# A change to a kernel

A Trainium2 kernel in raw Bass. Each change is traced through the code before it is run; then its result is given, and at the end why.

## The inputs

From the reference program:

~~~python
D_MODEL = 2048
BATCH = 1
SEQ = 256
DEPTH = 1
DEC_BATCH = 8
DEC_SEQ = 4
PAST_LEN = 256
PAGE_SIZE = 128
RW_HEADS = 16
RW_HEAD = 64
RW_WIDTH = RW_HEADS * RW_HEAD
D_DECAY_LORA = 96
D_AAA_LORA = 96
D_GATE_LORA = 128
RW_COLS = 3 * RW_WIDTH + D_DECAY_LORA + D_AAA_LORA + D_GATE_LORA
GN_EPS = 64e-5
ATT_HEADS = 8
KV_HEADS = 2
HEAD_DIM = 128
ATT_WIDTH = ATT_HEADS * HEAD_DIM
KV_WIDTH = KV_HEADS * HEAD_DIM
IDX_HEADS = 16
IDX_DIM = 64
IDX_W_SCALE = (IDX_HEADS * IDX_DIM) ** -0.5
TOPK_MAX = 256
Q_BLOCK = 128
ROPE_THETA = 10000.0
ATT_COLS = ATT_WIDTH + 2 * KV_WIDTH + IDX_HEADS * IDX_DIM + IDX_DIM + IDX_HEADS
GATE_COLS = 2 * D_MODEL
IN_COLS = RW_COLS + ATT_COLS + GATE_COLS
D_FF = 5632
CONV_W = 3
RMS_EPS = 1e-6
kernel_name = "rwkv7_dsa_gated_hybrid_step"
~~~

The reference program's inputs, by name, type and shape:

~~~text
x_prompt: float32 [1, 256, 2048]
x_sample: float32 [8, 4, 2048]
cache_k: float32 [1, 20, 128, 2, 128]
cache_v: float32 [1, 20, 128, 2, 128]
cache_kidx: float32 [1, 20, 128, 64]
state_wkv: float32 [1, 8, 16, 64, 64]
state_shift: float32 [1, 8, 3392]
state_conv: float32 [1, 8, 2, 5632]
page_table: int32 [8, 2]
norm1: float32 [1, 2048]
w_in: float32 [1, 2048, 10128]
rw_mu: float32 [1, 3392]
rw_w0: float32 [1, 1024]
rw_w2: float32 [1, 96, 1024]
rw_a0: float32 [1, 1024]
rw_a2: float32 [1, 96, 1024]
rw_g2: float32 [1, 128, 1024]
rw_k_k: float32 [1, 1024]
rw_k_a: float32 [1, 1024]
rw_r_k: float32 [1, 1024]
rw_lnx_w: float32 [1, 1024]
rw_lnx_b: float32 [1, 1024]
p_rw: float32 [1, 1024, 2048]
p_att: float32 [1, 1024, 2048]
w_o: float32 [1, 2048, 2048]
norm2: float32 [1, 2048]
w_up: float32 [1, 2048, 11264]
conv_w: float32 [1, 3, 5632]
conv_b: float32 [1, 5632]
w_down: float32 [1, 5632, 2048]
norm_f: float32 [2048]
~~~

## The kernel

This version passes the check below. Parts that the changes do not touch are left out, as marked.

~~~python
from contextlib import ExitStack
import numpy as np
import concourse.bass as bass
from concourse import mybir
F32 = mybir.dt.float32
F32R = mybir.dt.float32r
I32 = mybir.dt.int32
ALU = mybir.AluOpType
ACT = mybir.ActivationFunctionType
AX = mybir.AxisListType
P = 128
D_MODEL = 2048
SEQ = 256
DB, DS = 8, 4
NS = DB * DS
N = SEQ + NS
PAST = 256
PAGE = 128
# ... lines 19 to 21 left out
RW_COLS = 3 * RW_WIDTH + LORA_W + LORA_A + LORA_G
GN_EPS = 64e-5
AH, KVH, HDIM = 8, 2, 128
IH, ID = 16, 64
IDX_SCALE = (IH * ID) ** -0.5
TOPK_P = min(256, SEQ // 4)
TOPK_S = min(256, (PAST + DS) // 4)
ROPE_THETA = 10000.0
D_FF = 5632
RMS_EPS = 1e-6
DECAY_SCALE = -float(np.exp(-0.5))
KT = D_MODEL // P
FT = D_FF // P
RW_T = 27
ATT_T = 21
PAIRS = RW_WIDTH // P
E = 1 + SEQ + DB * (1 + DS)
# ... lines 39 to 44 stand in the diff
KEYS_S = PAST + DS
N_POOL = 20
BIGNEG = -1e30
MARK = -3e38
DK = 11
DU = FT // DK
GE = 2 + SEQ + DB * (2 + DS)
CE = GE - 2
U_IN = 0
U_GATE = U_IN + RW_T + ATT_T
U_P = U_GATE + 2 * KT
U_O = U_P + KT
U_UP = U_O + KT
U_DOWN = U_UP + 2 * FT
def constants():
# ... lines 60 to 96 left out
    for m in range(P):
        base, r = m // 64 * 64, m % 64
# ... lines 99 to 105 left out
    for name, half in (("head", HDIM // 2), ("idx", ID // 2)):
# ... lines 107 to 118 left out
    for half in range(2):
# ... lines 120 to 125 left out
    att = np.concatenate([np.asarray(v, np.float32) for v in a.values()], 1)
    ata, o = {}, 0
    for kx, v in a.items():
        ata[kx] = (o, v.shape[1])
        o += v.shape[1]
# ... lines 131 to 139 stand in the diff
        self.eng, self.sem, self.n, self.base = eng, sem, 0, 0
    def mark(self, ins):
        ins.then_inc(self.sem, 1)
        self.n += 1
    def sync(self):
        self.eng.wait_ge(self.sem, self.base + self.n)
    def done(self, ins):
        self.mark(ins)
        self.sync()
    def repeat(self, count, per, body, first=0):
# ... lines 150 to 154 left out
        self.base, self.n = start + (count - first) * per, 0
def rows_of(x):
    return x.rearrange("o p f -> (o p) f")
def step(x):
    return x.rearrange("p o f -> p (o f)")
def samples(x, width):
    return x.rearrange("p (b f) -> p b f", f=width)[:, :, width - DS:width]
def by_request(x):
    return x.rearrange("p (b t) -> p b t", t=DS)
def spread(x, axis, shape):
    return x.unsqueeze(axis).broadcast_to(shape)
def build(nc, a, o):
# ... lines 167 to 171 left out
        def take(name, shape, dt=F32):
# ... lines 173 to 184 left out
    PTAB = m("page_table", [1, 2 * DB], I32)
# ... lines 186 to 189 left out
    XN = m("x_split", [P, 2, KT, N], F32R)
# ... lines 191 to 196 left out
    COLS = m("cols", [P, RW_T + ATT_T, E])
    AC = m("att_consts", [P, ATT_C.shape[1]])
    SHP = m("shift_prev", [P, RW_T, DB])
    SHO = m("shift_out", [P, RW_T, 1 + DB])
# ... lines 201 to 203 left out
    KIC = m("ki_cache", [P, DB, PAST])
    BIASP = m("bias_prompt", [P, 2, SEQ])
    BIASS = m("bias_sample", [NS, KEYS_S])
    VNEW = m("v_new", [DS, 4, KVH * HDIM])
    QIS = m("qi_sample", [P, DB, 8, DS])
    WM = m("w_mix", [P, 4, NS])
    WI = m("w_idx", [P, 2, IH])
    M8 = m("max8", [P, 8])
    ST8 = m("softmax_stats", [P, 16])
    QZ = m("q_grouped", [P, KVH, 4, AH, DS])
    sel_at = m.at
    ACC = m("scores", [P, 2, SEQ])
    ACS = m("scores_s", [NS, KEYS_S])
    RELU = m("relu", [P, 2, 2 * SEQ + 16])
    m = region(sel_at)
    PROB = m("prob", [P, 4 * SEQ])
    PRT = m("prob_t", [P, 2 * 4 * P])
    VTOK = m("v_tok", [P, 2, KVH * HDIM])
# ... lines 222 to 294 left out
    def acst(name, rows=P):
        off, w = ATT_AT[name]
        return AC[0:rows, off:off + w]
    ident, mean_ones, head_ones = cst("ident"), cst("mean_ones"), cst("head_ones")
# ... lines 299 to 305 left out
    with ExitStack() as ctx:
        BK = [ctx.enter_context(nc.psum_tensor(f"bank{i}", [P, 512], F32)) for i in range(8)]
        sems = {}
        def sem(name):
            if name not in sems:
                sems[name] = ctx.enter_context(nc.semaphore(name))
            return sems[name]
        block = ctx.enter_context(nc.Block())
# ... lines 314 to 322 stand in the diff
        @block.sync
        def _(sp):
            sp.dma_start(XRAW[:], a["x"]).then_inc(sem("x_in"), 16)
            sp.dma_start(MC[:], a["main_c"]).then_inc(sem("main_c_in"), 16)
            sp.dma_start(NORMS[:], a["norms"]).then_inc(sem("norms_in"), 16)
            def load(n, slot, src, kt=KT):
                if not isinstance(n, int) or n >= 2:
                    sp.wait_ge(sem("w_split"), n - 1)
                dst = WRAW[:, slot, 0:kt, :].rearrange("p k c -> p (k c)")
                sp.dma_start(dst, src).then_inc(sem(f"w_in{slot}"), 16)
            def section(name, u0, count, per, kt=KT):
                src = a[name].rearrange("(g j) p f -> g j p f", j=per)
# ... lines 335 to 340 left out
                with sp.Fori(1 if u0 == 0 else 0, count // per) as g:
                    body(g)
            section("w_in", U_IN, RW_T + ATT_T, 4)
            section("w_gate", U_GATE, 2 * KT, 4)
            section("w_p", U_P, KT, 4)
# ... lines 346 to 359 stand in the diff
            return not isinstance(n, int) or n >= 2
        def split_lo(eng, n, slot, kt=KT):
            eng.wait_ge(sem("w_hi"), n + 1)
            eng.tensor_tensor(WLO[:, slot, 0:kt], WRAW[:, slot, 0:kt], WHI[:, slot, 0:kt].bitcast(F32),
                             ALU.subtract).then_inc(sem("w_split"), 1)
        def split_hi(act, n, slot, kt=KT):
            act.wait_ge(sem(f"w_in{slot}"), unit_landed(n, slot))
            if n_ge2(n):
                act.wait_ge(sem("unit_done"), n - 1)
            actv(WHI[:, slot, 0:kt], WRAW[:, slot, 0:kt], ACT.Copy).then_inc(sem("w_hi"), 1)
# ... lines 370 to 372 left out
        def _(pe):
# ... lines 374 to 378 left out
            def blocks(n, slot, ks, out, rhs, first=True, last=True, kt=KT):
                for k in ks:
                    hi, lo, w, wl = rhs[:, 0, k0(k, rhs)], rhs[:, 1, k0(k, rhs)], WHI[:, slot, k], WLO[:, slot, k]
                    mm(out, wl, hi, start=first and k == ks[0], stop=False, skip_group_check=True)
                    mm(out, w, lo, start=False, stop=False, skip_group_check=True)
                    ins = mm(out, w, hi, start=False, stop=last and k == ks[-1], skip_group_check=True)
                return ins
# ... lines 386 to 391 left out
            def in_units(g):
                for j in range(4):
                    n = g * 4 + j
                    pe.wait_ge(sem("w_split"), n + 1)
                    if n_ge2(n):
# ... lines 397 to 440 stand in the diff
                                 start=True, stop=True)
                ins.then_inc(sem("dots"), 1)
# ... lines 443 to 481 stand in the diff
                    out = BK[7][32 * b:32 * b + 32]
                    for g in range(KVH):
                        q = QZ[:, g, b].rearrange("p h t -> p (h t)")
                        c0 = SEQ + DS * (4 * half + b)
                        mm(out[:, 0:PAST], q, KC[:, b, g, :], start=False, stop=False, skip_group_check=True)
# ... lines 487 to 493 stand in the diff
                        c0 = SEQ + DS * (4 * half + b)
# ... lines 495 to 508 stand in the diff
                        c0 = b * 32 + g * 16
                        for kc in range(2):
                            mm(out, VC[:, b, kc, g * P:(g + 1) * P], PRT[:, kc * P + c0:kc * P + c0 + 16],
                               start=kc == 0, stop=False)
# ... lines 513 to 518 stand in the diff
                    while count:
                        j, k = divmod(pos[0], KT)
                        todo = min(count, KT - k)
                        n = it * 4 + (U_GATE + j)
                        if k == 0:
                            pe.wait_ge(sem("w_split"), n + 1)
                            pe.wait_ge(sem("unit_out"), n - 1)
                        ins = blocks(n, j % 2, range(k, k + todo), BK[j % 2][:, 0:N], XN, k == 0, k + todo == KT)
                        if k + todo == KT:
                            ins.then_inc(sem("unit_done"), 1)
                        pos[0] += todo
                        count -= todo
# ... lines 531 to 727 left out
                    pe.wait_ge(sem("w_split"), n + 1)
# ... lines 729 to 732 left out
                    blocks(n, j % 2, range(8, 16), BK[b + 1][:, 0:N], XN).then_inc(sem("unit_done"), 1)
            pe.wait_ge(sem("unit_out"), U_P)
# ... lines 735 to 741 left out
                    pe.wait_ge(sem("w_split"), n + 1)
                    if not (isinstance(g, int) and j < 2):
                        pe.wait_ge(sem("h_sum"), g * 4 + (j - 1))
                    blocks(n, j % 2, range(KT), BK[j % 2][:, 0:N], XM).then_inc(sem("unit_done"), 1)
# ... lines 746 to 754 left out
                    pe.wait_ge(sem("w_split"), n + 1)
                    if not (isinstance(g, int) and j < 2):
                        pe.wait_ge(sem("up_out" if j % 2 else "gate_out"), g * 2 + (j // 2))
                    blocks(n, j % 2, range(KT), BK[j % 2][:, 0:N], XN).then_inc(sem("unit_done"), 1)
# ... lines 759 to 767 left out
                    pe.wait_ge(sem("w_split"), n + 1)
# ... lines 769 to 771 left out
                    blocks(n, j % 2, range(DK), BK[tile][:, 0:N], XF, q == 0, q == DU - 1).then_inc(sem("unit_done"), 1)
# ... lines 773 to 778 left out
        def _(act):
# ... lines 780 to 789 left out
            def norm_tail(k, rstd, tiles, split):
                act.wait_ge(sem("norm_ms"), k + 1)
                actv(rstd[:], rstd[:], ACT.Sqrt).then_inc(sem("norm_rms"), 1)
                if split:
                    for i in range(4):
                        act.wait_ge(sem("normed"), 4 * k + i + 1)
                        actv(XN[:, 0, 4 * i:4 * i + 4, :], tiles[:, 4 * i:4 * i + 4, :], ACT.Copy).then_inc(sem("x_hi"), 1)
# ... lines 797 to 801 left out
            act.dma_start(AC[:], a["att_c"]).then_inc(sem("att_c_in"), 16)
            def in_units(g):
                for j in range(4):
# ... lines 805 to 821 stand in the diff
                ins = actv(by_request(RT[:, g, SEQ:N]), samples(COLS[:, T_V + g, 1 + SEQ:E], 5), ACT.Copy)
            ins.then_inc(sem("v_compact"), 1)
            act.wait_ge(sem("v_compact"), 1)
# ... lines 825 to 884 stand in the diff
                def stream(j):
                    n = it * 4 + (U_GATE + j)
                    act.wait_ge(sem("unit_done"), n + 1)
                    actv(step(gatesv[:, bass.ds(it, 1), j, :]), BK[j % 2][:, 0:N], ACT.Tanh,
                         scale=0.5).then_inc(sem("unit_out"), 1)
                    split_hi(act, n + 2, j % 2)
                act.wait_ge(sem("rkv"), v)
                actv(SQK[:], RKV[:, 1, :], ACT.Square, scale=PRM[:, PR_KK:PR_KK + 1]).then_inc(sem("kk_sq"), 1)
                act.wait_ge(sem("z_mm"), v)
                actv(LDT[:, 0:2, :].rearrange("p t f -> p (t f)"), BK[2][:, 0:2 * P], ACT.Tanh, scale=0.5)
                actv(LDT[0:NS, 2, :], BK[2][0:NS, 2 * P:3 * P], ACT.Tanh, scale=0.5).then_inc(sem("z_tanh"), 1)
                act.wait_ge(sem("a_mm"), v)
                actv(AG[:], BK[3][:, 0:N], ACT.Tanh, bias=PRM[:, PR_A0H:PR_A0H + 1], scale=0.5).then_inc(sem("a_tanh"), 1)
                act.wait_ge(sem("g_mm"), v)
                actv(step(rwv[:, 2, bass.ds(it, 1), 0:N]), BK[6][:, 0:N], ACT.Copy).then_inc(sem("g_sb"), 1)
# ... lines 900 to 921 left out
                for x in range(2):
                    src = BK[3][:, 0:DB * 2 * DS].rearrange("p (b x t) -> p x b t", b=DB, x=2)[:, x]
# ... lines 924 to 949 left out
                    act.wait_ge(sem("unit_done"), n + 1)
# ... lines 951 to 975 left out
                    act.wait_ge(sem("unit_done"), n + 1)
# ... lines 977 to 993 left out
            act.wait_ge(sem("unit_done"), U_DOWN)
# ... lines 995 to 1007 left out
            for i in range(4):
                act.wait_ge(sem("normed"), 8 + i + 1)
                act.dma_start(o["y"][:, 4 * i:4 * i + 4, :], YO[:, 4 * i:4 * i + 4, :]).then_inc(sem("out_done"), 16)
        @block.gpsimd
        def _(pool):
# ... lines 1013 to 1021 stand in the diff
                    keys = slice(j * PAGE, (j + 1) * PAGE)
                    for g in range(KVH):
# ... lines 1024 to 1040 stand in the diff
                split_lo(pool, n + 2, 0)
                if not last:
                    pool.wait_ge(sem("g_mm"), v)
                    pool.dma_start(LORA[:], rows3(a["lora"][bass.ds(it + 1, 1)])).then_inc(sem("lora_in"), 16)
                split_lo(pool, n + 3, 1)
# ... lines 1046 to 1054 left out
                if not last:
                    pool.dma_start(SIN[:], rows3(a["state_s"][bass.ds(it + 1, 1)])).then_inc(sem("sin_in"), 16)
                pool.wait_ge(sem("stout_done"), v * 32)
                if not last:
                    pool.tensor_tensor(STT[:], ident, ident, ALU.subtract).then_inc(sem("state"), 1)
# ... lines 1060 to 1070 left out
        def _(dve):
# ... lines 1072 to 1093 left out
            V.memset(COLS[:, RW_T:, 1 + SEQ:E:5], 0.0)
            dve.wait_ge(sem("shp_in"), 16)
            V.tensor_copy(COLS[:, 0:RW_T, 1 + SEQ:E:5], SHP[:]).then_inc(sem("slots"), 1)
            V.memset(QZ[:].rearrange("p g b h t -> p (g b h t)"), 0.0)
            def in_units(g):
# ... lines 1099 to 1110 stand in the diff
                dve.wait_ge(sem("rot"), i + 1)
                V.tensor_tensor(RT[:, 0, :], BK[2 + i % 2][:, 0:TE], acst("sin_" + kind), ALU.mult).then_inc(sem("rot_used"), 1)
                st.done(V.tensor_tensor(RT[:, 1, :], COLS[:, t, 1:E], acst("cos_" + kind), ALU.mult))
                dve.wait_ge(sem("rot_used"), i + 1)
# ... lines 1115 to 1119 left out
                V.tensor_tensor(dst, samples(RT[:, 0, SEQ:TE], 5), samples(RT[:, 1, SEQ:TE], 5),
                                ALU.add).then_inc(sem("roped"), 1)
                dve.wait_ge(sem("roped"), i + 1)
                st.sync()
            dve.wait_ge(sem("wi_t"), 1)
            V.tensor_scalar(WI[:], BK[4][:, 0:2 * P].rearrange("p (q f) -> p q f", q=2)[:, :, WI_ROW:WI_ROW + IH],
                            IDX_SCALE, None, ALU.mult).then_inc(sem("wi_sb"), 1)
            dve.wait_ge(sem("wi_rows"), 1)
# ... lines 1128 to 1152 stand in the diff
                    if topk < 8:
                        st.done(V.memset(m8[:, topk:8], MARK))
# ... lines 1155 to 1176 stand in the diff
                st.done(V.reciprocal(ST8[:, 8:12], ST8[:, 4:8]))
                for r in range(4):
                    ins = V.tensor_scalar(PROB[:, r * SEQ:(r + 1) * SEQ], PROB[:, r * SEQ:(r + 1) * SEQ],
# ... lines 1180 to 1204 stand in the diff
            dve.wait_ge(sem("lmu_in"), 16)
            def mix(src, dst, mu):
                st.done(V.tensor_tensor(DIFF[:], src[:, :, 0:TE], src[:, :, 1:E], ALU.subtract))
# ... lines 1208 to 1213 left out
            mix(COLS[:, T_LW:T_LG + 1, :], RKV, LMU).then_inc(sem("lora_mix"), 1)
# ... lines 1215 to 1219 left out
            def pair(it):
# ... lines 1221 to 1226 left out
                src = rwv[:, :, bass.ds(it, 1), :].rearrange("p j o e -> p (j o) e")
# ... lines 1228 to 1374 left out
            dve.wait_ge(sem("w_split"), U_P + 2)
# ... lines 1376 to 1388 left out
                    dve.wait_ge(sem("unit_done"), n + 1)
# ... lines 1390 to 1405 left out
                    dve.wait_ge(sem("unit_done"), n + 1)
# ... lines 1407 to 1441 left out
                dve.wait_ge(sem("unit_done"), n + 2)
# ... lines 1443 to 1460 left out
                        dve.wait_ge(sem("unit_done"), n + 1)
# ... lines 1462 to 1469 left out
def units(w, tiles=None):
    k, n = w.shape
    return np.ascontiguousarray(w.reshape(k // P, P, n // P, P).transpose(2, 1, 0, 3)).reshape(n // P, P, k)
# ... lines 1473 to 1482 left out
def kernel(**inputs):
# ... lines 1484 to 1488 left out
    w_in = w1["w_in"]
    rw, att, gate = w_in[:, :RW_COLS], w_in[:, RW_COLS:-2 * D_MODEL], w_in[:, -2 * D_MODEL:]
    att_n = (AH + 2 * KVH) * HDIM
    qi = att[:, att_n:att_n + IH * ID]
    ki = att[:, att_n + IH * ID:att_n + IH * ID + ID]
    wi = att[:, att_n + IH * ID + ID:]
    rw = rw_tiles(rw)
    lw = rw[:, T_LW * P:(T_LW + 1) * P]
    rw = np.concatenate([rw[:, :T_LW * P], lw[:, :WI_ROW], wi, lw[:, WI_ROW + IH:], rw[:, (T_LW + 1) * P:]], 1)
# ... lines 1498 to 1504 stand in the diff
    up = units(w1["w_up"])
    arr["w_up"] = np.stack([up[:FT], up[FT:]], 1).reshape(2 * FT, P, D_MODEL)
    arr["w_down"] = units(w1["w_down"]).reshape(KT, P, DU, DK * P).transpose(0, 2, 1, 3).reshape(KT * DU, P, DK * P)
    arr["norms"] = np.stack([tiles_of(w1["norm1"]), tiles_of(w1["norm2"]), tiles_of(x["norm_f"])], 1)
# ... lines 1509 to 1528 left out
    arr = {f"in_{k}": np.ascontiguousarray(v) for k, v in arr.items()}
# ... lines 1530 to 1537 left out
    ki = r["ki"].T
# ... lines 1539 to 1552 left out
~~~

## The check

Each version is built for the chip and then run in the instruction-level simulator with its race detector on. The run must end, and the outputs must be finite and agree with the reference within bounds. A version can fail by a data race, a semaphore race, a deadlock, NaN or inf, wrong values, a read of memory that it has not written, or a refusal by the build. The simulator fills memory that was never written with NaN and refuses most reads of bytes that still belong to an earlier tile. The race detector takes semaphore waits and drains, with what follows from them, as order. Queue order serves between TensorE's matmuls and transposes, except in the row-tile case below; on another engine it does not order a compute instruction's write after an earlier compute instruction's read, whatever the distance. It also counts as data races, when nothing orders them, two engines on one PSUM bank and 32-partition quadrant, reads included; two matmuls from different row tiles of one tiling mode into one bank and quadrant; and two Pool instructions in which different Q7 cores both read or both write the same 16 partitions, the cores being counted from each operand's start partition. A wait on an engine's compute instruction covers its earlier compute instructions. Most reads of SBUF or PSUM bytes last written under another tensor's name are refused, padding included.

## Change 1, to the kernel above

~~~diff
--- before.py
+++ after.py
@@ -39,6 +39,7 @@
 TE = E - 1
 T_LW, T_LA, T_LG = 24, 25, 26
 T_Q, T_K, T_V, T_QI, T_KI = 27, 35, 37, 39, 47
+FIRST_COLS = 24
 WI_ROW = 96
 CH = 64
 NCH = SEQ // CH
@@ -131,9 +132,11 @@
     return main, at, att, ata
 MAIN_C, MAIN_AT, ATT_C, ATT_AT = constants()
 ROPE_TILES = [T_KI] + [T_QI + i for i in range(8)] + [T_K, T_K + 1] + [T_Q + i for i in range(8)]
-PROMPT_STEPS = [(0, 0), (0, 1), (1, 0), (1, 1)]
+ATT_STEPS = [("sample", 0), (0, 0), (0, 1), (1, 0), (1, 1), ("sample", 1)]
 PAIR_STEPS = 20
 UP_STEPS = 6
+POOL_LOADS_FROM = 13
+FILL_ROPE, FILL_TOPK_S, FILL_DOTS, FILL_TOPK, FILL_SCORES, FILL_SOFTMAX, FILL_P_T = 4, 24, 2, 64, 8, 8, 10
 (PR_MUR, PR_MUK, PR_MUV, PR_A0H, PR_KK, PR_KA, PR_RK, PR_LW, PR_LB, NPRM) = range(10)
 class Steps:
     def __init__(self, eng, sem):
@@ -314,9 +317,7 @@
         mm, tr = nc.tensor.matmul, nc.tensor.transpose
         actv = nc.scalar.activation
         V = nc.vector
-        FORI_IN, FORI_UP, FORI_P = (RW_T + ATT_T) // 4, FT // 2, KT // 4
-        N_UNITS = U_DOWN + KT * DU
-        OUT_DMAS = [0]
+        FORI_UP, FORI_P = FT // 2, KT // 4
         colsv = COLS[:].rearrange("p (g j) e -> p g j e", j=4)
         rwv = COLS[:, 0:24, :].rearrange("p (j h) e -> p j h e", j=3)
         gatesv = GATES[:].rearrange("p (g j) n -> p g j n", j=4)
@@ -346,14 +347,14 @@
             section("w_o", U_O, KT, 4)
             section("w_up", U_UP, 2 * FT, 4)
             section("w_down", U_DOWN, KT * DU, 8, DK)
-            sp.wait_ge(sem("att_out"), 16 * 3)
+            sp.wait_ge(sem("att_out"), 16 * 4)
             sp.wait_ge(sem("sout_done"), 16 * PAIRS)
             sp.wait_ge(sem("stout_done"), 32 * PAIRS)
-            sp.wait_ge(sem("out_done"), 16 * 6)
+            sp.wait_ge(sem("out_done"), 16 * 5)
         def settle(eng):
             eng.wait_ge(sem("x_split"), 4)
         def mix_scores(pe, c):
-            pe.wait_ge(sem("relu"), 16 + c + 1)
+            pe.wait_ge(sem("relu"), c + 1)
             mm(BK[6][0:NS, 0:KEYS_S], WM[:, c, :], RELU[:, c % 2, 0:KEYS_S], start=c == 0,
                stop=c == 3).then_inc(sem("mixed"), 1)
         def n_ge2(n):
@@ -397,44 +398,49 @@
                         pe.wait_ge(sem("unit_out"), n - 1)
                     blocks(n, j % 2, range(KT), BK[j % 2][:, 0:N], XN).then_inc(sem("unit_done"), 1)
             in_units(0)
-            with pe.Fori(1, FORI_IN) as g:
+            with pe.Fori(1, FIRST_COLS // 4) as g:
                 in_units(g)
+            made = [0]
+            def fill(count):
+                while count and made[0] < FIRST_COLS * KT:
+                    j, k = divmod(made[0], KT)
+                    todo = min(count, KT - k)
+                    n = FIRST_COLS + j
+                    if k == 0:
+                        pe.wait_ge(sem("w_split"), n + 1)
+                        pe.wait_ge(sem("unit_out"), n - 1)
+                    ins = blocks(n, j % 2, range(k, k + todo), BK[j % 2][:, 0:N], XN, k == 0, k + todo == KT)
+                    if k + todo == KT:
+                        ins.then_inc(sem("unit_done"), 1)
+                    made[0] += todo
+                    count -= todo
             pe.wait_ge(sem("att_c_in"), 16)
-            pe.wait_ge(sem("unit_out"), U_GATE)
+            pe.wait_ge(sem("unit_out"), FIRST_COLS)
             pe.wait_ge(sem("slots"), 1)
             for i, t in enumerate(ROPE_TILES):
                 if i >= 2:
                     pe.wait_ge(sem("rot_used"), i - 1)
                 rot = acst("rot_head") if t < T_V else acst("rot_idx")
                 mm(BK[2 + i % 2][:, 0:TE], rot, COLS[:, t, 1:E], start=True, stop=True).then_inc(sem("rot"), 1)
+                fill(FILL_ROPE)
             for qt in range(2):
                 ins = tr(BK[4][:, qt * P:(qt + 1) * P], COLS[:, T_LW, 1 + qt * P:1 + (qt + 1) * P], ident)
             ins.then_inc(sem("wi_t"), 1)
             mm(BK[5][:, 0:NS], acst("sel_head"), samples(COLS[:, T_LW, 1 + SEQ:E], 5), start=True,
                stop=True).then_inc(sem("wi_rows"), 1)
             pe.wait_ge(sem("roped"), len(ROPE_TILES))
-            for qt in range(2):
-                for i in range(8):
-                    n = qt * 8 + i
-                    if n == 1:
-                        pe.wait_ge(sem("wi_sb"), 1)
-                        pe.wait_ge(sem("w_mix"), 1)
-                    if n >= 2:
-                        pe.wait_ge(sem("relu"), n - 1)
-                    for par in range(2):
-                        r = slice(64 * par, 64 * par + 64)
-                        ins = mm(BK[2 + n % 2 * 2 + par][:, 0:SEQ], COLS[r, T_QI + i, qt * P:(qt + 1) * P],
-                                 COLS[r, T_KI, 0:SEQ], start=True, stop=True)
-                    ins.then_inc(sem("dots"), 1)
             pe.wait_ge(sem("ki_in"), 16 * 2 * 2 * DB)
             for c in range(4):
-                n = 16 + c
-                pe.wait_ge(sem("relu"), n - 1)
+                if c == 1:
+                    pe.wait_ge(sem("wi_sb"), 1)
+                    pe.wait_ge(sem("w_mix"), 1)
+                if c >= 2:
+                    pe.wait_ge(sem("relu"), c - 1)
                 for b2 in range(2):
                     b = 2 * c + b2
                     for par in range(2):
                         r = slice(64 * par, 64 * par + 64)
-                        out = BK[2 + n % 2 * 2][64 * par + 32 * b2:64 * par + 32 * b2 + 32]
+                        out = BK[2 + c % 2 * 2][64 * par + 32 * b2:64 * par + 32 * b2 + 32]
                         q = QIS[r, b].rearrange("p h t -> p (h t)")
                         mm(out[:, 0:PAST], q, KIC[r, b, :], start=True, stop=True)
                         ins = mm(out[:, PAST:KEYS_S], q, COLS[r, T_KI, SEQ + DS * b:SEQ + DS * b + DS],
@@ -443,39 +449,27 @@
                 if c >= 1:
                     mix_scores(pe, c - 1)
             mix_scores(pe, 3)
+            fill(FILL_TOPK_S)
+            for n in range(4, 20):
+                qt, i = divmod(n - 4, 8)
+                pe.wait_ge(sem("relu"), n - 1)
+                for par in range(2):
+                    r = slice(64 * par, 64 * par + 64)
+                    ins = mm(BK[2 + n % 2 * 2 + par][:, 0:SEQ], COLS[r, T_QI + i, qt * P:(qt + 1) * P],
+                             COLS[r, T_KI, 0:SEQ], start=True, stop=True)
+                ins.then_inc(sem("dots"), 1)
+                fill(FILL_DOTS)
             pe.wait_ge(sem("v_compact"), 1)
             pe.wait_ge(sem("relu"), 20)
             for kc in range(2):
                 for g in range(KVH):
                     ins = tr(BK[4][:, (kc * KVH + g) * P:(kc * KVH + g + 1) * P], RT[:, g, kc * P:(kc + 1) * P], ident)
             ins.then_inc(sem("v_t"), 1)
-            for n, (qt, g) in enumerate(PROMPT_STEPS):
+            fill(FILL_TOPK)
+            def sample_scores(half):
                 pe.wait_ge(sem("bias_ready"), 1)
-                if n >= 1:
-                    pe.wait_ge(sem("s_used"), n)
-                for r in range(4):
-                    ins = mm(BK[2 + r // 2][:, r % 2 * SEQ:(r % 2 + 1) * SEQ],
-                             COLS[:, T_Q + 4 * g + r, qt * P:(qt + 1) * P], COLS[:, T_K + g, 0:SEQ],
-                             start=True, stop=True)
-                ins.then_inc(sem("s_mm"), 1)
-                pe.wait_ge(sem("prob"), n + 1)
-                pe.wait_ge(sem("v_tok"), 1)
-                for kc in range(2):
-                    for r in range(4):
-                        ins = tr(BK[4 + kc][:, r * P:(r + 1) * P], PROB[:, r * SEQ + kc * P:r * SEQ + (kc + 1) * P], ident)
-                ins.then_inc(sem("p_t"), 1)
-                pe.wait_ge(sem("p_sb"), n + 1)
-                pe.wait_ge(sem("p_sb2"), n + 1)
-                for kc in range(2):
-                    ins = mm(BK[6][:], VTOK[:, kc, g * P:(g + 1) * P], PRT[:, kc * 512:(kc + 1) * 512],
-                             start=kc == 0, stop=kc == 1)
-                ins.then_inc(sem("pv"), 1)
-            for half in range(2):
-                n = 4 + half
                 pe.wait_ge(sem("q_grouped"), half + 1)
                 pe.wait_ge(sem("kv_in"), 16 * 32 * (half + 1))
-                if half:
-                    pe.wait_ge(sem("exp"), 5)
                 mm(BK[7][:, 0:KEYS_S], acst("sel_query", NS)[:, half * P:(half + 1) * P], BIASS[:], start=True, stop=False,
                    skip_group_check=True)
                 for b in range(4):
@@ -487,7 +481,7 @@
                         ins = mm(out[:, PAST:KEYS_S], q, COLS[:, T_K + g, c0:c0 + DS], start=False, stop=g == 1,
                                  skip_group_check=True)
                 ins.then_inc(sem("s_mm"), 1)
-                if half == 0:
+                if half:
                     pe.wait_ge(sem("s_used"), 4)
                 for b in range(4):
                     for g in range(KVH):
@@ -495,14 +489,20 @@
                         i = b * KVH + g
                         ins = tr(BK[2 + i // 4][0:DS, i % 4 * P:(i % 4 + 1) * P], RT[:, g, c0:c0 + DS], ident)
                 ins.then_inc(sem("v_new_t"), 1)
+            def sample_step(n, half):
                 pe.wait_ge(sem("prob"), n + 1)
-                pe.wait_ge(sem("p_sb"), n)
+                if half:
+                    pe.wait_ge(sem("p_sb"), n)
+                else:
+                    pe.wait_ge(sem("v_tok"), 1)
                 tr(BK[4][:, 0:P], PROB[:, 0:P], ident)
                 tr(BK[4][:, P:2 * P], PROB[:, P:2 * P], ident)
                 tr(BK[4][0:DS, 2 * P:3 * P], PROB[:, 2 * P:KEYS_S], ident).then_inc(sem("p_t"), 1)
+                fill(FILL_P_T)
                 pe.wait_ge(sem("p_sb"), n + 1)
                 pe.wait_ge(sem("v_new"), half + 1)
-                pe.wait_ge(sem("o_sb"), n)
+                if n:
+                    pe.wait_ge(sem("o_sb"), n)
                 for b in range(4):
                     for g in range(KVH):
                         out = BK[6][:, (b * KVH + g) * 16:(b * KVH + g + 1) * 16]
@@ -513,6 +513,46 @@
                         ins = mm(out, VNEW[:, b, g * P:(g + 1) * P], PRT[0:DS, 2 * P + c0:2 * P + c0 + 16],
                                  start=False, stop=True)
                 ins.then_inc(sem("pv"), 1)
+            def prompt_scores(p, qt, g):
+                if p:
+                    pe.wait_ge(sem("s_used"), p)
+                else:
+                    pe.wait_ge(sem("v_new"), 1)
+                for r in range(4):
+                    ins = mm(BK[2 + r // 2][:, r % 2 * SEQ:(r % 2 + 1) * SEQ],
+                             COLS[:, T_Q + 4 * g + r, qt * P:(qt + 1) * P], COLS[:, T_K + g, 0:SEQ],
+                             start=True, stop=True)
+                ins.then_inc(sem("s_mm"), 1)
+            def prompt_step(n, g):
+                pe.wait_ge(sem("prob"), n + 1)
+                for kc in range(2):
+                    for r in range(4):
+                        ins = tr(BK[4 + kc][:, r * P:(r + 1) * P], PROB[:, r * SEQ + kc * P:r * SEQ + (kc + 1) * P], ident)
+                ins.then_inc(sem("p_t"), 1)
+                fill(FILL_P_T)
+                pe.wait_ge(sem("p_sb"), n + 1)
+                pe.wait_ge(sem("p_sb2"), n)
+                pe.wait_ge(sem("o_sb"), n)
+                for kc in range(2):
+                    ins = mm(BK[6][:], VTOK[:, kc, g * P:(g + 1) * P], PRT[:, kc * 512:(kc + 1) * 512],
+                             start=kc == 0, stop=kc == 1)
+                ins.then_inc(sem("pv"), 1)
+            def scores(n):
+                if ATT_STEPS[n][0] == "sample":
+                    sample_scores(ATT_STEPS[n][1])
+                else:
+                    prompt_scores(n - 1, *ATT_STEPS[n])
+            scores(0)
+            for n, (kind, which) in enumerate(ATT_STEPS):
+                fill(FILL_SCORES)
+                if n + 1 < len(ATT_STEPS):
+                    scores(n + 1)
+                fill(FILL_SOFTMAX)
+                if kind == "sample":
+                    sample_step(n, which)
+                else:
+                    prompt_step(n, which)
+            fill(FIRST_COLS * KT)
             def pair(it):
                 pos = [0]
                 def fill(count):
@@ -805,17 +845,27 @@
                     n = g * 4 + j
                     act.wait_ge(sem("unit_done"), n + 1)
                     if isinstance(g, int):
-                        tile = COLS[:, n, :]
+                        tile = COLS[:, FIRST_COLS + n, :]
                     else:
-                        tile = step(colsv[:, bass.ds(g, 1), j, :])
-                    actv(tile[:, 1:1 + SEQ], BK[j % 2][:, 0:SEQ], ACT.Copy)
-                    actv(samples(tile[:, 1 + SEQ:E], 5), by_request(BK[j % 2][:, SEQ:N]), ACT.Copy).then_inc(sem("unit_out"), 1)
+                        tile = step(colsv[:, bass.ds(g + FIRST_COLS // 4, 1), j, :])
+                    unit_out(tile, j)
                     split_hi(act, n + 2, j % 2)
+            def unit_out(tile, j):
+                actv(tile[:, 1:1 + SEQ], BK[j % 2][:, 0:SEQ], ACT.Copy)
+                actv(samples(tile[:, 1 + SEQ:E], 5), by_request(BK[j % 2][:, SEQ:N]), ACT.Copy).then_inc(sem("unit_out"), 1)
             in_units(0)
-            with act.Fori(1, FORI_IN) as g:
+            with act.Fori(1, FIRST_COLS // 4) as g:
                 in_units(g)
-            act.wait_ge(sem("shift_out"), 1)
-            act.dma_start(o["shift"], SHO[:]).then_inc(sem("out_done"), 16)
+            made = [0, 0]
+            def filled(count):
+                made[0] = min(made[0] + count, FIRST_COLS * KT)
+                while made[1] < made[0] // KT:
+                    n = FIRST_COLS + made[1]
+                    act.wait_ge(sem("unit_done"), n + 1)
+                    unit_out(COLS[:, made[1], :], n % 2)
+                    split_hi(act, n + 2, n % 2)
+                    made[1] += 1
+            filled(FILL_ROPE * len(ROPE_TILES))
             act.wait_ge(sem("roped"), len(ROPE_TILES))
             for g in range(KVH):
                 actv(RT[:, g, 0:SEQ], COLS[:, T_V + g, 1:1 + SEQ], ACT.Copy)
@@ -825,60 +875,73 @@
             act.dma_start(o["v"], RT[:, :, 0:N]).then_inc(sem("att_out"), 16)
             act.dma_start(o["k"], COLS[:, T_K:T_K + KVH, 0:N]).then_inc(sem("att_out"), 16)
             act.dma_start(o["ki"], COLS[0:ID, T_KI, 0:N]).then_inc(sem("att_out"), 16)
-            for n in range(16):
+            for c in range(4):
+                act.wait_ge(sem("dots"), c + 1)
+                if c >= 2:
+                    act.wait_ge(sem("mixed"), c - 1)
+                actv(RELU[:, c % 2, 0:KEYS_S], BK[2 + c % 2 * 2][:, 0:KEYS_S], ACT.Relu).then_inc(sem("relu"), 1)
+            filled(FILL_TOPK_S)
+            for n in range(4, 20):
                 act.wait_ge(sem("dots"), n + 1)
-                if n >= 2:
-                    act.wait_ge(sem("relu_used"), n - 1)
+                if n < 6:
+                    act.wait_ge(sem("mixed"), n - 1)
+                else:
+                    act.wait_ge(sem("relu_used"), n - 5)
                 for par in range(2):
                     ins = actv(RELU[:, n % 2, par * SEQ:(par + 1) * SEQ], BK[2 + n % 2 * 2 + par][:, 0:SEQ], ACT.Relu)
                 ins.then_inc(sem("relu"), 1)
-            for c in range(4):
-                act.wait_ge(sem("dots"), 16 + c + 1)
-                if c < 2:
-                    act.wait_ge(sem("relu_used"), 15 + c)
-                else:
-                    act.wait_ge(sem("mixed"), c - 1)
-                actv(RELU[:, c % 2, 0:KEYS_S], BK[2 + c % 2 * 2][:, 0:KEYS_S], ACT.Relu).then_inc(sem("relu"), 1)
+                filled(FILL_DOTS)
+            filled(FILL_TOPK)
             act.wait_ge(sem("v_t"), 1)
             act.wait_ge(sem("bias_ready"), 1)
             actv(VTOK[:].rearrange("p k f -> p (k f)"), BK[4][:], ACT.Copy).then_inc(sem("v_tok"), 1)
-            for n, (qt, g) in enumerate(PROMPT_STEPS):
-                act.wait_ge(sem("s_max"), n + 1)
-                for r in range(4):
-                    ins = actv(PROB[:, r * SEQ:(r + 1) * SEQ], PROB[:, r * SEQ:(r + 1) * SEQ], ACT.Exp,
-                               bias=ST8[:, r:r + 1], accum_out=ST8[:, 4 + r:5 + r])
-                ins.then_inc(sem("exp"), 1)
+            def sample_values(n, half):
+                act.wait_ge(sem("v_new_t"), half + 1)
+                if half:
+                    act.wait_ge(sem("pv"), 1)
+                for x in range(2):
+                    ins = actv(VNEW[:, 2 * x:2 * x + 2, :].rearrange("t b f -> t (b f)"), BK[2 + x][0:DS, :], ACT.Copy)
+                ins.then_inc(sem("v_new"), 1)
+            for n, (kind, which) in enumerate(ATT_STEPS):
+                if kind == "sample":
+                    sample_values(n, which)
+                    act.wait_ge(sem("s_max"), n + 1)
+                    actv(PROB[:, 0:KEYS_S], BK[7][:, 0:KEYS_S], ACT.Exp, bias=ST8[:, 0:1], scale=HDIM ** -0.5,
+                         accum_out=ST8[:, 4:5]).then_inc(sem("exp"), 1)
+                else:
+                    act.wait_ge(sem("s_max"), n + 1)
+                    for r in range(4):
+                        ins = actv(PROB[:, r * SEQ:(r + 1) * SEQ], PROB[:, r * SEQ:(r + 1) * SEQ], ACT.Exp,
+                                   bias=ST8[:, r:r + 1], accum_out=ST8[:, 4 + r:5 + r])
+                    ins.then_inc(sem("exp"), 1)
+                filled(FILL_SCORES + FILL_SOFTMAX)
                 act.wait_ge(sem("p_t"), n + 1)
                 if n:
                     act.wait_ge(sem("pv"), n)
-                actv(PRT[:, 0:512], BK[4][:], ACT.Copy).then_inc(sem("p_sb"), 1)
+                if kind == "sample":
+                    actv(PRT[:, 0:2 * P], BK[4][:, 0:2 * P], ACT.Copy)
+                    actv(PRT[0:DS, 2 * P:3 * P], BK[4][0:DS, 2 * P:3 * P], ACT.Copy).then_inc(sem("p_sb"), 1)
+                else:
+                    actv(PRT[:, 0:512], BK[4][:], ACT.Copy).then_inc(sem("p_sb"), 1)
+                filled(FILL_P_T)
                 act.wait_ge(sem("pv"), n + 1)
-                actv(COLS[:, T_Q + 4 * g:T_Q + 4 * g + 4, qt * P:(qt + 1) * P],
-                     BK[6][:].rearrange("p (r q) -> p r q", r=4), ACT.Copy).then_inc(sem("o_sb"), 1)
-            for half in range(2):
-                n = 4 + half
-                act.wait_ge(sem("s_max"), n + 1)
-                actv(PROB[:, 0:KEYS_S], BK[7][:, 0:KEYS_S], ACT.Exp, bias=ST8[:, 0:1], scale=HDIM ** -0.5,
-                     accum_out=ST8[:, 4:5]).then_inc(sem("exp"), 1)
-                act.wait_ge(sem("p_t"), n + 1)
-                act.wait_ge(sem("pv"), n)
-                actv(PRT[:, 0:2 * P], BK[4][:, 0:2 * P], ACT.Copy)
-                actv(PRT[0:DS, 2 * P:3 * P], BK[4][0:DS, 2 * P:3 * P], ACT.Copy).then_inc(sem("p_sb"), 1)
-                act.wait_ge(sem("v_new_t"), half + 1)
-                for x in range(2):
-                    ins = actv(VNEW[:, 2 * x:2 * x + 2, :].rearrange("t b f -> t (b f)"), BK[2 + x][0:DS, :], ACT.Copy)
-                ins.then_inc(sem("v_new"), 1)
-                act.wait_ge(sem("pv"), n + 1)
-                c0 = SEQ + 16 * half
-                for b in range(4):
-                    ins = actv(COLS[:, T_Q:T_Q + AH, c0 + DS * b:c0 + DS * b + DS],
-                               BK[6][:, b * 32:b * 32 + 32].rearrange("p (h t) -> p h t", t=DS), ACT.Copy)
-                ins.then_inc(sem("o_sb"), 1)
+                if kind == "sample":
+                    c0 = SEQ + 16 * which
+                    for b in range(4):
+                        ins = actv(COLS[:, T_Q:T_Q + AH, c0 + DS * b:c0 + DS * b + DS],
+                                   BK[6][:, b * 32:b * 32 + 32].rearrange("p (h t) -> p h t", t=DS), ACT.Copy)
+                    ins.then_inc(sem("o_sb"), 1)
+                else:
+                    actv(COLS[:, T_Q + 4 * which:T_Q + 4 * which + 4, kind * P:(kind + 1) * P],
+                         BK[6][:].rearrange("p (r q) -> p r q", r=4), ACT.Copy).then_inc(sem("o_sb"), 1)
+            filled(FIRST_COLS * KT)
+            act.wait_ge(sem("shift_out"), 1)
+            act.dma_start(o["shift"], SHO[:]).then_inc(sem("att_out"), 16)
             act.wait_ge(sem("lora_mix"), 1)
             actv(COLS[0:LORA_W, T_LW, 0:N], RKV[0:LORA_W, 0, :], ACT.Tanh)
             actv(COLS[0:LORA_A, T_LA, 0:N], RKV[0:LORA_A, 1, :], ACT.Copy)
             actv(COLS[:, T_LG, 0:N], RKV[:, 2, :], ACT.Tanh, scale=0.5).then_inc(sem("lora_act"), 1)
-            act.wait_ge(sem("att_out"), 3 * 16)
+            act.wait_ge(sem("att_out"), 4 * 16)
             def pair(it):
                 v = it + 1
                 halves = [slice(0, 64), slice(64, 128)]
@@ -1013,9 +1076,7 @@
             pool.dma_start(PTAB[:], a["page_table"]).then_inc(sem("ptab_in"), 16)
             pool.wait_ge(sem("ptab_in"), 16)
             pool.wait_ge(sem("x_split"), 4)
-            for b in range(DB):
-                if b == 4:
-                    pool.wait_ge(sem("pv"), 5)
+            def load_kv(b):
                 for j in range(2):
                     i = 2 * b + j
                     page = pool.value_load(PTAB[0:1, i:i + 1], min_val=0, max_val=N_POOL - 1)
@@ -1024,17 +1085,25 @@
                         pool.dma_start(KC[:, b % 4, g, keys], rows_of(a["cache_k"][bass.ds(page, 1), g])).then_inc(sem("kv_in"), 16)
                         pool.dma_start(VC[:, b % 4, j, g * P:(g + 1) * P],
                                        rows_of(a["cache_v"][bass.ds(page, 1), g])).then_inc(sem("kv_in"), 16)
-                    if b < 4:
-                        for b2 in (b, b + 4):
-                            page = pool.value_load(PTAB[0:1, 2 * b2 + j:2 * b2 + j + 1], min_val=0, max_val=N_POOL - 1)
-                            for par in range(2):
-                                pool.dma_start(KIC[64 * par:64 * par + 64, b2, keys],
-                                               rows_of(a["cache_kidx"][bass.ds(page, 1)])).then_inc(sem("ki_in"), 16)
+            for b in range(DB):
+                for j in range(2):
+                    page = pool.value_load(PTAB[0:1, 2 * b + j:2 * b + j + 1], min_val=0, max_val=N_POOL - 1)
+                    for par in range(2):
+                        pool.dma_start(KIC[64 * par:64 * par + 64, b, j * PAGE:(j + 1) * PAGE],
+                                       rows_of(a["cache_kidx"][bass.ds(page, 1)])).then_inc(sem("ki_in"), 16)
+            for b in range(4):
+                load_kv(b)
+            for n in range(FIRST_COLS + 2, U_GATE + 2):
+                split_lo(pool, n, n % 2)
+                late = n - FIRST_COLS - POOL_LOADS_FROM
+                if late >= 0 and late < 4:
+                    if late == 0:
+                        pool.wait_ge(sem("pv"), 1)
+                    load_kv(4 + late)
             pool.wait_ge(sem("pair_done"), 1)
             pool.memset(STT[:], 0.0).then_inc(sem("state"), 1)
             pool.dma_start(LORA[:], a["lora"][0]).then_inc(sem("lora_in"), 16)
             pool.dma_start(SIN[:], a["state_s"][0]).then_inc(sem("sin_in"), 16)
-            pool.wait_ge(sem("w_split"), U_GATE + 2)
             def pair(it, last):
                 v = it + 1
                 n = it * 4 + U_GATE
@@ -1099,12 +1168,8 @@
                 for j in range(4):
                     split_lo(dve, g * 4 + (j + 2), j % 2)
             in_units(0)
-            with dve.Fori(1, FORI_IN) as g:
+            with dve.Fori(1, FIRST_COLS // 4) as g:
                 in_units(g)
-            dve.wait_ge(sem("unit_out"), U_GATE)
-            dve.wait_ge(sem("slots"), 1)
-            V.tensor_copy(SHO[:, :, 0:1], COLS[:, 0:RW_T, SEQ:SEQ + 1])
-            V.tensor_copy(SHO[:, :, 1:1 + DB], COLS[:, 0:RW_T, SEQ + 5:E:5]).then_inc(sem("shift_out"), 1)
             dve.wait_ge(sem("att_c_in"), 16)
             for i, t in enumerate(ROPE_TILES):
                 kind = "head" if t < T_V else "idx"
@@ -1128,25 +1193,7 @@
             for c in range(4):
                 ins = V.tensor_tensor(WM[:, c, :], BK[5][:, 0:NS], acst("m_query")[:, c * NS:(c + 1) * NS], ALU.mult)
             ins.then_inc(sem("w_mix"), 1)
-            dve.wait_ge(sem("wi_sb"), 1)
-            for qt in range(2):
-                for i in range(8):
-                    n = qt * 8 + i
-                    dve.wait_ge(sem("relu"), n + 1)
-                    for par in range(2):
-                        src = RELU[:, n % 2, par * SEQ:(par + 1) * SEQ]
-                        w = WI[:, qt, 2 * i + par:2 * i + par + 1]
-                        base = ACC[:, qt, :] if i or par else acst("causal")[:, qt * SEQ:(qt + 1) * SEQ]
-                        ins = V.scalar_tensor_tensor(ACC[:, qt, :], src, w, base, ALU.mult, ALU.add)
-                        st.done(ins) if par == 0 else None
-                    ins.then_inc(sem("relu_used"), 1)
-                    dve.wait_ge(sem("relu_used"), n + 1)
-            dve.wait_ge(sem("mixed"), 4)
-            st.done(V.tensor_tensor(ACS[:], BK[6][0:NS, 0:KEYS_S], acst("causal_s", NS), ALU.add))
-            for scores, topk, bias, causal in (
-                    (ACC[:, 0, :], TOPK_P, BIASP[:, 0, :], acst("causal")[:, 0:SEQ]),
-                    (ACC[:, 1, :], TOPK_P, BIASP[:, 1, :], acst("causal")[:, SEQ:2 * SEQ]),
-                    (ACS[:], TOPK_S, BIASS[:], acst("causal_s", NS))):
+            def select(scores, topk, bias, causal):
                 m8 = M8[0:scores.shape[0], :]
                 while topk > 0:
                     st.done(V.max(m8, scores))
@@ -1155,22 +1202,53 @@
                     st.done(V.match_replace(scores, m8, scores, MARK))
                     topk -= 8
                 st.done(V.tensor_scalar(scores, scores, MARK / 2, -BIGNEG, ALU.is_lt, ALU.mult))
-                ins = V.scalar_tensor_tensor(bias, scores, BIGNEG, causal, ALU.add, ALU.add)
-                if bias.shape[0] == P:
+                return V.scalar_tensor_tensor(bias, scores, BIGNEG, causal, ALU.add, ALU.add)
+            dve.wait_ge(sem("mixed"), 4)
+            st.done(V.tensor_tensor(ACS[:], BK[6][0:NS, 0:KEYS_S], acst("causal_s", NS), ALU.add))
+            st.done(select(ACS[:], TOPK_S, BIASS[:], acst("causal_s", NS)))
+            dve.wait_ge(sem("wi_sb"), 1)
+            for n in range(4, 20):
+                qt, i = divmod(n - 4, 8)
+                dve.wait_ge(sem("relu"), n + 1)
+                for par in range(2):
+                    src = RELU[:, n % 2, par * SEQ:(par + 1) * SEQ]
+                    w = WI[:, qt, 2 * i + par:2 * i + par + 1]
+                    base = ACC[:, qt, :] if i or par else acst("causal")[:, qt * SEQ:(qt + 1) * SEQ]
+                    ins = V.scalar_tensor_tensor(ACC[:, qt, :], src, w, base, ALU.mult, ALU.add)
+                    st.done(ins) if par == 0 else None
+                ins.then_inc(sem("relu_used"), 1)
+                dve.wait_ge(sem("relu_used"), n - 3)
+            for qt in range(2):
+                ins = select(ACC[:, qt, :], TOPK_P, BIASP[:, qt, :], acst("causal")[:, qt * SEQ:(qt + 1) * SEQ])
+                if qt == 0:
                     st.done(ins)
             ins.then_inc(sem("bias_ready"), 1)
             dve.wait_ge(sem("bias_ready"), 1)
-            for n, (qt, g) in enumerate(PROMPT_STEPS):
+            def group_queries(half):
+                for g in range(KVH):
+                    for b in range(4):
+                        c0 = SEQ + DS * (4 * half + b)
+                        ins = V.tensor_copy(QZ[:, g, b, 4 * g:4 * g + 4, :], COLS[:, T_Q + 4 * g:T_Q + 4 * g + 4, c0:c0 + DS])
+                ins.then_inc(sem("q_grouped"), 1)
+            group_queries(0)
+            for n, (kind, which) in enumerate(ATT_STEPS):
                 dve.wait_ge(sem("s_mm"), n + 1)
                 if n:
                     dve.wait_ge(sem("p_t"), n)
-                else:
-                    dve.wait_ge(sem("mixed"), 4)
+                if kind == "sample":
+                    st.done(V.tensor_reduce(ST8[:, 1:2], BK[7][:, 0:KEYS_S], AX.X, ALU.max, negate=True))
+                    V.tensor_scalar(ST8[:, 0:1], ST8[:, 1:2], HDIM ** -0.5, None, ALU.mult).then_inc(sem("s_max"), 1)
+                    if which == 0:
+                        group_queries(1)
+                    dve.wait_ge(sem("exp"), n + 1)
+                    st.done(V.reciprocal(ST8[:, 8:9], ST8[:, 4:5]))
+                    V.tensor_scalar(PROB[:, 0:KEYS_S], PROB[:, 0:KEYS_S], ST8[:, 8:9], None, ALU.mult).then_inc(sem("prob"), 1)
+                    continue
                 for r in range(4):
                     ins = V.scalar_tensor_tensor(PROB[:, r * SEQ:(r + 1) * SEQ], BK[2 + r // 2][:, r % 2 * SEQ:(r % 2 + 1) * SEQ],
-                                                 HDIM ** -0.5, BIASP[:, qt, :], ALU.mult, ALU.add)
+                                                 HDIM ** -0.5, BIASP[:, kind, :], ALU.mult, ALU.add)
                 ins.then_inc(sem("s_used"), 1)
-                dve.wait_ge(sem("s_used"), n + 1)
+                dve.wait_ge(sem("s_used"), n)
                 V.tensor_reduce(ST8[:, 0:4], PROB[:].rearrange("p (r k) -> p r k", r=4), AX.X, ALU.max,
                                 negate=True).then_inc(sem("s_max"), 1)
                 dve.wait_ge(sem("exp"), n + 1)
@@ -1180,25 +1258,12 @@
                                           ST8[:, 8 + r:9 + r], None, ALU.mult)
                 ins.then_inc(sem("prob"), 1)
                 dve.wait_ge(sem("p_t"), n + 1)
-                if n:
-                    dve.wait_ge(sem("pv"), n)
+                dve.wait_ge(sem("pv"), n)
                 V.tensor_copy(PRT[:, 512:1024], BK[5][:]).then_inc(sem("p_sb2"), 1)
-            for half in range(2):
-                n = 4 + half
-                if half:
-                    dve.wait_ge(sem("s_mm"), 5)
-                for g in range(KVH):
-                    for b in range(4):
-                        c0 = SEQ + DS * (4 * half + b)
-                        ins = V.tensor_copy(QZ[:, g, b, 4 * g:4 * g + 4, :], COLS[:, T_Q + 4 * g:T_Q + 4 * g + 4, c0:c0 + DS])
-                ins.then_inc(sem("q_grouped"), 1)
-                dve.wait_ge(sem("s_mm"), n + 1)
-                st.done(V.tensor_reduce(ST8[:, 1:2], BK[7][:, 0:KEYS_S], AX.X, ALU.max, negate=True))
-                V.tensor_scalar(ST8[:, 0:1], ST8[:, 1:2], HDIM ** -0.5, None, ALU.mult).then_inc(sem("s_max"), 1)
-                dve.wait_ge(sem("p_t"), n)
-                dve.wait_ge(sem("exp"), n + 1)
-                st.done(V.reciprocal(ST8[:, 8:9], ST8[:, 4:5]))
-                V.tensor_scalar(PROB[:, 0:KEYS_S], PROB[:, 0:KEYS_S], ST8[:, 8:9], None, ALU.mult).then_inc(sem("prob"), 1)
+            dve.wait_ge(sem("unit_out"), U_GATE)
+            dve.wait_ge(sem("slots"), 1)
+            V.tensor_copy(SHO[:, :, 0:1], COLS[:, 0:RW_T, SEQ:SEQ + 1])
+            V.tensor_copy(SHO[:, :, 1:1 + DB], COLS[:, 0:RW_T, SEQ + 5:E:5]).then_inc(sem("shift_out"), 1)
             dve.wait_ge(sem("o_sb"), 6)
             dve.wait_ge(sem("pv"), 6)
             dve.wait_ge(sem("prm_in"), 16)
@@ -1498,7 +1563,7 @@
     arr = {}
     arr["x"] = tokens.T.reshape(KT, P, N).transpose(1, 0, 2)
     arr["main_c"], arr["att_c"] = MAIN_C, ATT_C
-    arr["w_in"] = units(np.concatenate([rw, att[:, :att_n], qi, ki, ki], 1))
+    arr["w_in"] = np.roll(units(np.concatenate([rw, att[:, :att_n], qi, ki, ki], 1)), -FIRST_COLS, 0)
     arr["w_gate"] = units(gate)
     arr["w_p"] = np.concatenate([units(w1["p_rw"]), units(w1["p_att"])], 2)
     arr["w_o"] = units(w1["w_o"])
~~~

### Trace

1. The hunks, in order.
 - Constants: `FIRST_COLS = 24`, `ATT_STEPS`, fill counts, `POOL_LOADS_FROM = 13`; `FORI_IN`, `N_UNITS`, `OUT_DMAS` go.
 - SP: final waits become `att_out` 64 and `out_done` 80. `mix_scores` waits `relu` c+1.
 - PE: six loop groups, then `fill` issues units 24..47 into BK0/BK1 between attention steps. Sample index scores come first; a sample step opens and closes the softmax sequence.
 - ACT: COLS tile offset, `filled`, `relu` order, VNEW/PRT/o_sb order, and the shift DMA moved late onto `att_out`.
 - Pool: KIC loads first, `load_kv`, splits 26..49; its `w_split` wait goes.
 - DVE: `select`, reordered ACS/ACC, QZ grouping, late SHO copies.
 - Host: `w_in` rolled by -24.

2. Does every unit reach its own tile? After the roll, unit n holds tile (n+24) mod 48. ACT's g=0 writes `FIRST_COLS + n`, 24..27. For g=1..5, `g + FIRST_COLS // 4` gives groups 7..11, tiles 28..47. `filled` writes `COLS[:, made[1], :]`, tiles 0..23 for units 24..47. Parities agree because 24 is even. All `ROPE_TILES`, V and `T_LW` lie in 24..47, and PE waits `unit_out` 24 before using them.

3. `w_split` changes producer. DVE's loop g=0..5 splits through unit 25 (value 26); Pool starts at 26. With Pool's wait removed, could Pool's increment stand in for DVE's last one? Pool's split 26 waits `w_hi` 27, from ACT's `split_hi(26)` after `unit_done` 25. Unit 24 needs 16 k-steps, or four `fill(FILL_ROPE)` calls, ending at i=3. Before that PE executes `pe.wait_ge(sem("rot_used"), i - 1)` with values 1 and 2. `rot_used` comes from DVE instructions following split 25, and a wait covers earlier instructions on that engine. The handover is therefore ordered. Pool continues to 49, and the pair loop continues at 50.

4. Can Pool's wait for `pv` 1 deadlock? late=0 falls at n=37, after split 37, so `w_split` stands at 38. PE's fill total before the first `pv` is 76+24+32+64+8+8+10 = 222. Steps 208..221 belong to j=13, unit 37, which needs `w_split` 38. Unit 38 would start only at 224. Unit 37 also needs `unit_out` 36, supplied by ACT's `filled(FILL_TOPK)` (196 covers j through 11). It fits with two steps to spare. Split 38 then follows load 4, and PE starts unit 38 only in the next step.

5. Do later fills cycle with ACT? Unit j starts at 16j and needs ACT past j-2, finished at 16(j-1). In a step starting at m, a start in `FILL_P_T` relies on a finish before m+10, drained by ACT's 16-step `filled` before it waits `p_t`. A start in the first 16 relies on the preceding step, drained before its `pv` wait. A middle trip, n=3: m=274, j=17 ends at 288 within softmax fill (290), and j=19 starts at 304 in n=4. The last trip ends at 352, and the final fill reaches 384. In the dots loop, j=8 starts at 128, after ACT drained j=6 at 112. None blocks.

6. Index scores. c=0..3 alternate BK2 and BK4; PE waits `wi_sb` and `w_mix` before c=1 overwrites BK4. At n=4 ACT waits `mixed` 3, at n=5 `mixed` 4, freeing both RELU slots; n=6 waits `relu_used` 1, the count of n=4. PE's `relu` n-1 frees the bank pairs. DVE's `relu_used` n-3 gives 1 at n=4 and 16 at n=19, ordering ACC updates. ACS and ACC selections end with `st.done` or the `bias_ready` wait.

7. PROB and PRT reuse the ACC/ACS/RELU region. The first PROB write is ACT's sample Exp after `s_max` 1, which DVE issues after `bias_ready`. Exp fills `PROB[:, 0:KEYS_S]` on all partitions before DVE scales it. PRT columns 256..383 are written and read on DS partitions only. No byte is read under an old name.

8. BK7: the wait on `exp` 5 disappeared. Could half 1 overwrite it during half 0's Exp? `sample_step(0)` waits `prob` 1, and DVE's `prob` follows `exp` 1 and its own reduce. Covered transitively.

9. BK2/BK3: half 0's V transposes follow `relu` 20; ACT copies to VNEW and signals `v_new` 1; `prompt_scores(0)` waits for that. p=1..3 wait `s_used` p. Half 1's transposes wait `s_used` 4. VNEW's second write waits `pv` 1. Both sample steps wait `v_new`.

10. BK4/BK5/BK6 and PRT: steps 1..4 wait `o_sb` n before BK6, and `p_sb2` n with n starting at 1, matching four prompt increments. ACT and DVE wait `pv` n before overwriting PRT. Each BK4 or BK5 transpose follows the previous step's `p_sb` or `p_sb2`; the first BK4 one waits `v_tok`.

11. DVE statistics: step 1 overwrites `ST8[:, 1:2]`, which step 0's scaling read; the `exp` 1 wait covers that read through `s_max`. `p_t` n covers earlier reads of ST8 8..11 and PROB. `group_queries(1)` follows `s_mm` 1, the last half-0 read of QZ, and reads columns 272..287, while ACT's first output goes to 256..271.

12. KC/VC: `kv_in` 512 is 32 DMAs, and batches 4..7 are issued only after `pv` 1, so no later increment can meet that wait. For 1024, Pool needs split 40, hence j=14, done at 240; PE asks at 308. `ki_in` 512 is 32 DMAs.

13. Shift: DVE waits `unit_out` 48 and copies SHO before `lora_mix`, and ACT overwrites `T_LW..T_LG` only after that. `att_out` has four DMAs and waits only for 64. `out_done` loses exactly the shift DMA. Any hidden use of the deleted names cannot be seen.

14. The forecast is a pass. The riskiest new access is Pool's first `w_split` increment after DVE's last; `rot_used` before unit 24 completes closes it. The tightest count, 222 against 224, also holds. The remaining doubt lies in omitted lines.

Verdict before the run: it passes the check (chance of passing: 83 in 100).

### Result

The version passed the check.

## Why change 1 passed

A near version deadlocked:

~~~text
DeadlockException: Deadlock detected!
simulate(): machine quiescent with 64 timeline(s) still parked — deadlock:
  core 0 I-1188: parked on SemWait { wait: SyncWait { sync_type: semaphore, id: 126, ant_name: Some("relu"), wait_mode: sem_ge_imm, wait_value: Some(17), wait_reg: None }, receive_overhead_ns: 29 }
  core 0 I-5052: parked on SemWait { wait: SyncWait { sync_type: semaphore, id: 123, ant_name: Some("dots"), wait_mode: sem_ge_imm, wait_value: Some(3), wait_reg: None }, receive_overhead_ns: 4 }
[cut]
~~~

From that version to this one:

~~~diff
--- before.py
+++ after.py
@@ -136,5 +136,5 @@
 PAIR_STEPS = 20
 UP_STEPS = 6
-POOL_LOADS_FROM = 18
+POOL_LOADS_FROM = 13
 FILL_ROPE, FILL_TOPK_S, FILL_DOTS, FILL_TOPK, FILL_SCORES, FILL_SOFTMAX, FILL_P_T = 4, 24, 2, 64, 8, 8, 10
 (PR_MUR, PR_MUK, PR_MUV, PR_A0H, PR_KK, PR_KA, PR_RK, PR_LW, PR_LB, NPRM) = range(10)
@@ -355,5 +355,5 @@
             eng.wait_ge(sem("x_split"), 4)
         def mix_scores(pe, c):
-            pe.wait_ge(sem("relu"), 16 + c + 1)
+            pe.wait_ge(sem("relu"), c + 1)
             mm(BK[6][0:NS, 0:KEYS_S], WM[:, c, :], RELU[:, c % 2, 0:KEYS_S], start=c == 0,
                stop=c == 3).then_inc(sem("mixed"), 1)
~~~

The easiest break is the renumbered score counters. Sample scores now run first, so ACT's steps c = 0..3 raise `relu` to 1..4. In `mix_scores`, `pe.wait_ge(sem("relu"), c + 1)` therefore asks for 1..4.

The near version kept `16 + c + 1`. `mix_scores(pe, 0)` is called at c=1, after two `dots` increments, so PE parks on `relu` 17. ACT has raised `relu` only to 2 and needs `dots` 3. The message shows exactly those waits, I-1188 and I-5052. The rule comes from the code: each wait needs an increment that lies behind the other.

The other differing line, `POOL_LOADS_FROM`, holds too. With 13, Pool issues `load_kv(7)` after split 40, which needs unit 38, done at fill step 240. PE asks for all `kv_in` at step 308. With 18 the load would follow split 45, which needs unit 43, done at step 320. PE would wait at 308 without issuing the rest, a second cycle (not run). At the other end, `pv` 1 needs fill steps through 221, and unit 38, whose split stands behind Pool's `pv` wait, starts at 224.

On a chip. No chip run of this version is shown, and a pass in the simulator leaves that open.

The trace in hindsight. The forecast was right. Steps 4, 5 and 12 decided the fill and load schedule, and their counts 222, 224, 240 and 308 recount correctly. Step 6 treats the score reordering but never tests `mix_scores`; step 1 only lists its new value, so the line behind the near version's deadlock was left uncounted.

Step 7 is false in "PRT columns 256..383 are written and read on DS partitions only": prompt steps write `PRT[:, 0:512]` and read `PRT[:, kc * 512:(kc + 1) * 512]` on all 128 partitions. Only sample steps use DS partitions there. Its conclusion stands.

The result settles step 13's doubt over the deleted names and step 14's doubt over omitted lines, as far as this check reaches.

To carry over. When a change reorders the producers of a counting semaphore, recount every wait on it, helper functions included. When loads are interleaved with fill work, compare the fill step that releases the load with the step at which the consumer asks for it.
